# A change to a kernel

A Trainium2 kernel in Tile. Each change is traced through the code before it is run; then its result is given, and at the end why.

## The inputs

From the reference program:

~~~python
D_MODEL = 1024
BATCH = 1
SEQ = 1024
DEPTH = 1
CHUNK = 64
EPS = 1e-6
GDN_HEADS = 4
GDN_DK = 128
GDN_DV = 128
GDN_CONV = 4
ATT_HEADS = 8
ATT_DH = 64
ATT_BAND = 9
REL_CLIP = 128
D_FF = 2816
FFN_CONV = 3
KEY_A = GDN_HEADS * GDN_DK
VAL_A = GDN_HEADS * GDN_DV
WIDTH_B = ATT_HEADS * ATT_DH
IN_SIZES = (KEY_A, KEY_A, VAL_A, VAL_A, GDN_HEADS, GDN_HEADS,
            WIDTH_B, WIDTH_B, WIDTH_B, D_MODEL, D_MODEL)
IN_SPLITS = tuple(sum(IN_SIZES[:i + 1]) for i in range(len(IN_SIZES) - 1))
D_IN = sum(IN_SIZES)
CONV_A = 2 * KEY_A + VAL_A
kernel_name = "hybrid_gdn_bandattn_convffn"
_drawn_inputs = setup_inputs
def setup_inputs(seed: int = 0) -> dict:
    key = jax.random.key(seed)
    ks = jax.random.split(key, 20)
    f32 = jnp.float32
    nrm = lambda k, shape, s: jax.random.normal(k, shape, f32) * s
    gain = lambda k, shape: 1.0 + 0.02 * jax.random.normal(k, shape, f32)
    dt = jnp.exp(jax.random.uniform(ks[4], (DEPTH, GDN_HEADS), f32, np.log(1e-3), np.log(1e-1)))
    return {
        "x": nrm(ks[0], (BATCH, SEQ, D_MODEL), 1.0),
        "norm_mix_w": gain(ks[1], (DEPTH, D_MODEL)),
        "w_in": nrm(ks[2], (DEPTH, D_MODEL, D_IN), D_MODEL ** -0.5),
        "conv_qkv_w": nrm(ks[3], (DEPTH, GDN_CONV, CONV_A), GDN_CONV ** -0.5),
        "a_log": jnp.log(jax.random.uniform(ks[5], (DEPTH, GDN_HEADS), f32, 1.0, 16.0)),
        "dt_bias": dt + jnp.log(-jnp.expm1(-dt)),
        "gdn_norm_w": gain(ks[6], (DEPTH, GDN_DV)),
        "w_branch_a": nrm(ks[7], (DEPTH, VAL_A, D_MODEL), VAL_A ** -0.5),
        "w_branch_b": nrm(ks[8], (DEPTH, WIDTH_B, D_MODEL), WIDTH_B ** -0.5),
        "rel_bias": nrm(ks[9], (DEPTH, ATT_HEADS, 2 * REL_CLIP + 1), 0.5),
        "w_out": nrm(ks[10], (DEPTH, D_MODEL, D_MODEL), D_MODEL ** -0.5),
        "norm_ffn_w": gain(ks[11], (DEPTH, D_MODEL)),
        "w_up": nrm(ks[12], (DEPTH, D_MODEL, 2 * D_FF), D_MODEL ** -0.5),
        "conv_ffn_w": nrm(ks[13], (DEPTH, FFN_CONV, 2 * D_FF), FFN_CONV ** -0.5),
        "conv_ffn_b": nrm(ks[14], (DEPTH, 2 * D_FF), 0.02),
        "w_down": nrm(ks[15], (DEPTH, D_FF, D_MODEL), D_FF ** -0.5),
        "norm_final_w": gain(ks[16], (D_MODEL,)),
    }
def setup_inputs(seed=0):
    import zlib
    import numpy as np
    out = dict(_drawn_inputs(seed))
    spreads = {}
    factors = {'norm_mix_w': 4.481,
     'gdn_norm_w': 7.719,
     'norm_ffn_w': 13.458,
     'conv_ffn_b': 13.927,
     'norm_final_w': 8.202,
     'rel_bias': 3.069}
    for name, (base, spread) in spreads.items():
        noise = np.random.default_rng([zlib.crc32(name.encode()), seed]).standard_normal(out[name].shape)
        drawn = base * np.exp(spread * noise) if base else spread * noise
        out[name] = __import__('jax').numpy.asarray(drawn.astype(out[name].dtype))
    for name, factor in factors.items():
        out[name] = (out[name] * factor).astype(out[name].dtype)
    return out
~~~

## The kernel

This version passes the check below. Parts that the changes do not touch are left out, as marked.

~~~python
import itertools
import concourse.bass as bass
import concourse.tile as tile
from concourse import bass_utils, mybir
from concourse._compat import with_exitstack
from contextlib import ExitStack
F32 = mybir.dt.float32
F32R = mybir.dt.float32r
AF = mybir.ActivationFunctionType
ALU = mybir.AluOpType
AX = mybir.AxisListType
PSUM = bass.MemoryType.PSUM
DRAM = bass.MemoryType.DRAM
P = 128
D = 1024
KT = D // P
T = 1024
NT = T // P
HN = 512
CH = 64
GH = 4
AH = 8
FF = 2816
FT = FF // P
EPS = 1e-6
NEG = -1.0e30
# ... lines 27 to 29 left out
OUT = (0, 3, 5, 3, 8)
APP = (10, 10, 10, 2)
APK = (7, 4, 3, None)
QN = (7, 3, 4, 5)
PR0 = 1
GFILL = (4, 4, 5, 5, 4)
PRI = 4000
AHEAD = 2
BAND = 640
@with_exitstack
def hybrid_kernel(ctx: ExitStack, tc: tile.TileContext, a):
    nc = tc.nc
    last = {}
    def mm(*args, **kw):
        last["mm"] = nc.tensor.matmul(*args, **kw).ins
    def behind(key="mm"):
        return tc.issue_after(last[key])
    cst = ctx.enter_context(tc.tile_pool(name="cst", bufs=1))
    wst = ctx.enter_context(tc.tile_pool(name="wst", bufs=2))
    sml = ctx.enter_context(tc.tile_pool(name="sml", bufs=8))
    stg = ctx.enter_context(tc.tile_pool(name="stg", bufs=2))
    bigx = ExitStack()
    big = bigx.enter_context(tc.tile_pool(name="big", bufs=1))
    dp = ctx.enter_context(tc.tile_pool(name="dp", bufs=1, space=DRAM))
    BH = big.tile([P, KT, T], F32R, name="BH")
    BL = big.tile([P, KT, T], F32R, name="BL")
    ident = cst.tile([P, P], F32, name="ident")
    mhalf = cst.tile([P, 16], F32, name="mhalf")
    nc.vector.memset(mhalf, -0.5)
    ones = cst.tile([P, 1], F32, name="ones")
    nc.vector.memset(ones, 1.0)
    def rsqrt(out, in_):
        n = in_.shape[-1]
        nc.gpsimd.tensor_tensor(out=out, in0=in_, in1=mhalf[:, 0:n], op=ALU.pow)
    def split(src, hi, lo, eng=None):
        nc.scalar.copy(hi, src)
        (eng or nc.gpsimd).tensor_tensor(out=lo, in0=src, in1=hi.bitcast(F32), op=ALU.subtract)
    def load_w(src, eng=None):
        nk = src.shape[1]
        raw = wst.tile([P, nk, P], F32, tag="raw", name="wraw")
        nc.sync.dma_start(raw, src)
        hi = wst.tile([P, nk, P], F32R, tag="hi", name="whi")
        lo = wst.tile([P, nk, P], F32R, tag="lo", name="wlo")
        split(raw, hi, lo, eng)
        return hi, lo
    def proj_into(ps, w, xh, xl, nk, e):
        wh, wl = w
        s = slice(e * HN, (e + 1) * HN)
        for k in range(nk):
            mm(ps[:, s], wh[:, k, :], xh[:, k, s], start=k == 0, stop=False)
            mm(ps[:, s], wh[:, k, :], xl[:, k, s], start=False, stop=False)
            mm(ps[:, s], wl[:, k, :], xh[:, k, s], start=False, stop=k == nk - 1)
    def proj(pool, w, xh, xl, nk):
        wh, wl = w
        ps = pool.tile([P, T], F32, tag="mm", name="psproj")
        for k in range(nk):
            for w_, x_, st, sp in ((wh, xh, k == 0, False), (wh, xl, False, False), (wl, xh, False, k == nk - 1)):
                for e in range(2):
                    s = slice(e * HN, (e + 1) * HN)
                    mm(ps[:, s], w_[:, k, :], x_[:, k, s], start=st, stop=sp)
        return ps
    def xs(x, k, s):
        return x[k][:, s] if isinstance(x, list) else x[:, k, s]
    side = []
    at = {}
    def proj_half(w, xh, xl, nk, e, ps=None):
        wh, wl = w
        if ps is None:
            ps = psP.tile([P, HN], F32, tag="p", name="psph")
# ... lines 99 to 109 left out
    def norm_tile(t, xt, wb, pool, psum, tag):
        junk = pool.tile([P, D], F32, tag="nh", name="junk")
        ssq = sml.tile([P, 1], F32, tag="ssq", name="ssq")
        nc.scalar.activation(junk, xt, AF.Square, accum_out=ssq)
        ms = sml.tile([P, 1], F32, tag="ms", name="ms")
        nc.vector.tensor_scalar(out=ms, in0=ssq, scalar1=1.0 / D, scalar2=EPS, op0=ALU.mult, op1=ALU.add)
        rs = sml.tile([P, 1], F32, tag="rs", name="rs")
        rsqrt(rs, ms)
        ht = pool.tile([P, D], F32, tag="nh", name="ht")
        nc.vector.scalar_tensor_tensor(out=ht, in0=xt, scalar=rs, in1=wb, op0=ALU.mult, op1=ALU.mult)
        s = slice(t * P, (t + 1) * P)
        for e in range(2):
            ps = psum.tile([P, HN], F32, tag=tag, name="pst")
# ... lines 123 to 130 left out
    psP = psx.enter_context(tc.tile_pool(name="psP", bufs=2, space=PSUM))
    psy = ExitStack()
    psa = psy.enter_context(tc.tile_pool(name="psa", bufs=3, space=PSUM))
    psc = psy.enter_context(tc.tile_pool(name="psc", bufs=3, space=PSUM))
    dO = dp.tile([GH, P, T], F32, name="dO")
    dG = dp.tile([2 * KT, P, T], F32, name="dG")
    def gate(i):
        w = load_w(a["w_tiles"][4 * GH + 12 + i])
        gt = stg.tile([P, T], F32, tag="gt", name="gt")
        for e in range(2):
            ps, s = proj_half(w, BH, BL, KT, e)
            nc.vector.tensor_mul(gt[:, s], ps, rb[:, s])
            nc.scalar.activation(gt[:, s], gt[:, s], AF.Tanh, scale=0.5)
            if e == 0:
                yield
        nc.sync.dma_start(dG[i], gt)
        yield
    gates = itertools.chain.from_iterable(gate(i) for i in range(2 * KT))
    def weave(main, fill, n_main, n_fill):
        done = 0
        for i, _ in enumerate(main):
            while done * n_main < (i + 1) * n_fill:
                next(fill, None)
                done += 1
        for _ in fill:
            pass
    gx = ExitStack()
    gw = gx.enter_context(tc.tile_pool(name="gw", bufs=1, reuse_waits="tile"))
    gp = gx.enter_context(tc.tile_pool(name="gp", bufs=1, reuse_waits="tile"))
    gc = gx.enter_context(tc.tile_pool(name="gc", bufs=1, reuse_waits="tile"))
    gd = gx.enter_context(tc.tile_pool(name="gd", bufs=2, space=DRAM))
    ones2 = gc.tile([P, P], F32, name="ones2")
    nc.vector.memset(ones2, 1.0)
    prm = gc.tile([P, 129], F32, name="prm")
    nc.sync.dma_start(prm, a["prm"])
    nw = prm[:, 49:57]
    rb = cst.tile([P, T], F32, name="rb")
    ws = []
    def first_split(e, step, wk=None):
        s = slice(e * HN, (e + 1) * HN)
        for q in range(2):
            xT = gp.tile([P, 4, HN], F32, tag="WQ", name="xT", bufs=3)
# ... lines 173 to 182 left out
    def first_rms(e):
        s = slice(e * HN, (e + 1) * HN)
        psr = psa.tile([P, HN], F32, tag="a", name="psrb")
        for i in range(4):
            xt = gp.tile([P, D], F32, tag=("Kd", "U")[i % 2], name="xt", bufs=2)
            nc.sync.dma_start(xt, a["x"][(4 * e + i) * P:(4 * e + i + 1) * P, :])
            ssq = sml.tile([P, 1], F32, tag="ssq", name="ssq")
            nc.scalar.activation(xt, xt, AF.Square, accum_out=ssq)
            ms = sml.tile([P, 1], F32, tag="ms", name="ms")
            nc.vector.tensor_scalar(out=ms, in0=ssq, scalar1=1.0 / D, scalar2=EPS, op0=ALU.mult, op1=ALU.add)
            rs = sml.tile([P, 1], F32, tag="rs", name="rs")
            rsqrt(rs, ms)
            dg = gp.tile([P, P], F32, tag=("Zt", "tmp", "Z11", "B1")[i], name="dg")
# ... lines 196 to 198 left out
    wraw = wst.tile([P, KT, P], F32, tag="raw", name="wraw")
    whi = wst.tile([P, KT, P], F32R, tag="hi", name="whi")
    wlo = wst.tile([P, KT, P], F32R, tag="lo", name="wlo")
    def first_w(k0, k1):
        k = slice(k0, k1)
        nc.sync.dma_start(wraw[:, k], a["w_tiles"][GH][:, k])
        split(wraw[:, k], whi[:, k], wlo[:, k], nc.vector)
# ... lines 206 to 211 left out
    wba2 = gp.tile([P, KT, 32], F32R, tag="mb", name="wba2")
# ... lines 213 to 222 left out
    wraw, whi, wlo = (gw.tile([P, KT, P], dt, tag=tg, name="wv") for dt, tg in ((F32, "sq"), (F32R, "nKs"), (F32R, "Vs")))
# ... lines 224 to 228 left out
    cm = gp.tile([P, 640], F32, tag="O", name="cm")
# ... lines 230 to 232 left out
    cn = gc.tile([P, 384], F32, name="cn")
# ... lines 234 to 236 left out
    baf = gp.tile([P, T], F32, tag="zs", name="baf")
    def ba_half(e):
        s = slice(e * HN, (e + 1) * HN)
        psb = psc.tile([P, HN], F32, tag="c", name="psba")
        for k in range(KT):
            mm(psb[0:32], wba2[:, k, :], BH[:, k, s], start=k == 0, stop=False)
            mm(psb[0:32], wba2[:, k, :], BL[:, k, s], start=False, stop=k == KT - 1)
        nc.vector.tensor_mul(baf[0:32, s], psb[0:32], rb[0:32, s])
    fold = gc.tile([32, 8], F32, name="fold")
    nc.sync.dma_start(fold, a["fold"])
    def decays():
        psg = psa.tile([P, HN], F32, tag="a", name="psbat")
# ... lines 249 to 251 left out
        beta = gc.tile([P, NT, GH], F32, name="beta")
# ... lines 253 to 255 left out
        tt = gc.tile([P, NT, GH], F32, name="tt")
        nc.vector.tensor_tensor(out=tt, in0=bav[:, :, GH:8], in1=dtb.unsqueeze(1).broadcast_to([P, NT, GH]), op=ALU.add)
        mx = gc.tile([P, NT, GH], F32, name="mx")
        nc.vector.tensor_scalar_max(mx, tt, 0.0)
        na = gc.tile([P, NT, GH], F32, name="na")
        nc.vector.scalar_tensor_tensor(out=na, in0=mx, scalar=-2.0, in1=tt, op0=ALU.mult, op1=ALU.add)
        y = gc.tile([P, NT, GH], F32, name="y")
        nc.scalar.activation(y, na, AF.Exp)
        u1 = gc.tile([P, NT, GH], F32, name="u1")
        nc.vector.tensor_scalar_add(u1, y, 1.0)
        lnu = gc.tile([P, NT, GH], F32, name="lnu")
        nc.scalar.activation(lnu, u1, AF.Ln)
        dl = gc.tile([P, NT, GH], F32, name="dl")
        nc.vector.scalar_tensor_tensor(out=dl, in0=u1, scalar=-1.0, in1=y, op0=ALU.add, op1=ALU.subtract)
        ru = gc.tile([P, NT, GH], F32, name="ru")
# ... lines 271 to 274 left out
        g = gc.tile([P, NT, GH], F32, name="g")
        nc.vector.tensor_tensor(out=g, in0=lnu, in1=nea.unsqueeze(1).broadcast_to([P, NT, GH]), op=ALU.mult)
        ghi = gc.tile([P, NT, GH], F32R, name="ghi")
        glo = gc.tile([P, NT, GH], F32R, name="glo")
        split(g, ghi, glo)
        mleR = gc.tile([P, P], F32R, name="mleR")
        nc.scalar.copy(mleR, mle)
        mgtR = gc.tile([P, P], F32R, name="mgtR")
        nc.scalar.copy(mgtR, mgt)
        psd = psa.tile([P, HN], F32, tag="a", name="psdec")
# ... lines 285 to 287 left out
        eg = gc.tile([P, 5, NT, GH], F32, name="eg")
        nc.scalar.activation(eg.rearrange("p f n h -> p (f n h)"), psd[:, 0:160], AF.Exp)
        neg0 = gc.tile([P, NT, GH], F32, name="neg0")
        nc.vector.tensor_scalar_mul(neg0, eg[:, 0], -1.0)
        ngt64 = gc.tile([P, CH], F32, name="ngt64")
# ... lines 293 to 296 left out
    for i in range(2):
        t_ = gp.tile([P, NT, P], F32, name=f"ptA{i}")
        nc.gpsimd.memset(t_, 0.0)
        ptA.append(t_)
    for i in range(1):
        t_ = gp.tile([P, NT, P], F32, name=f"zt{i}")
        nc.gpsimd.memset(t_, 0.0)
        zts.append(t_)
    def bc3(ap, n):
        return ap.unsqueeze(2).broadcast_to([P, NT, n])
    def conv_silu(ti, out, w=None, ps0=None):
        w = w or load_w(a["w_tiles"][ti])
        tail = sml.tile([P, 4], F32, tag="tail", name="tail")
        for e in range(2):
            ps, s = proj_half(w, BH, BL, KT, e, ps0 and ps0(e))
            u = gw.tile([P, 4 + HN], F32, tag="u", name="u", bufs=2)
# ... lines 313 to 319 left out
            acc = gw.tile([P, HN], F32, tag="acc", name="acc", bufs=2)
# ... lines 321 to 324 left out
            th = gw.tile([P, HN], F32, tag="th", name="th", bufs=2)
# ... lines 326 to 332 left out
    def gdn_qkv(h, w=(None, None, None), ps0=None):
        WQ = gp.tile([P, NT, 256], F32, tag="WQ", name="WQ", bufs=3)
        kf = gw.tile([P, T], F32, tag="kf", name="kf")
        vf = gw.tile([P, T], F32, tag="vf", name="vf")
        return {"h": h, "WQ": WQ, "kf": kf, "vf": vf}, [
            conv_silu(GH + h, lambda e, s: kf[:, s], w[0]),
            conv_silu(h, lambda e, s: WQ[:, 4 * e:4 * e + 4, 64:192], w[1]),
            conv_silu(2 * GH + h, lambda e, s: vf[:, s], w[2], ps0)]
    def gdn_prep(c):
# ... lines 342 to 345 left out
        for m_, n_ in zip(m64, ("gs", "gi")):
            gh = gp.tile([P, NT, CH], F32R, tag="gmh", name=n_ + "h")
            gl = gp.tile([P, NT, CH], F32R, tag="gml", name=n_ + "l")
# ... lines 349 to 352 left out
        nKs = gw.tile([P, NT, P], F32, tag="nKs", name="nKs")
        Kd = gp.tile([P, NT, P], F32, tag="Kd", name="Kd", bufs=2)
        Vs = gw.tile([P, NT, P], F32, tag="Vs", name="Vs")
        ssk = gp.tile([P, NT], F32, tag="ssk", name="ssk", bufs=2)
        rk = gp.tile([P, NT], F32, tag="rk", name="rk", bufs=2)
        bv = gp.tile([P, NT], F32, tag="bv", name="bv", bufs=2)
        nb = gp.tile([P, NT], F32, tag="nb", name="nb", bufs=2)
        nks = gp.tile([P, NT], F32, tag="nks", name="nks", bufs=2)
        jk = gp.tile([P, P], F32, tag="jk", name="jk")
        pks = []
        for e in range(2):
            psk = psa.tile([P, HN], F32, tag="a", name="psk")
# ... lines 365 to 379 left out
    def gdn_prep2(c):
        h, WQ, kf, vf, nKs, Vs, nks, bv, nb, gms, m64 = (c[n] for n in ("h", "WQ", "kf", "vf", "nKs", "Vs", "nks", "bv", "nb", "gms", "m64"))
        for e in range(2):
            psv = psa.tile([P, HN], F32, tag="a", name="psv")
# ... lines 384 to 387 left out
        psd = psa.tile([P, HN], F32, tag="a", name="psd")
        mm(psd, mleR, gms[0][0], start=True, stop=False)
        mm(psd, mleR, gms[0][1], start=False, stop=True)
        decb = gp.tile([P, NT, CH], F32, tag="decb", name="decb")
        nc.scalar.activation(decb.rearrange("p n j -> p (n j)"), psd, AF.Exp)
        mb = gp.tile([P, NT, CH], F32, tag="mb", name="mb")
        nc.gpsimd.tensor_tensor(out=mb, in0=ngt64.unsqueeze(1).broadcast_to([P, NT, CH]), in1=bc3(nb, CH), op=ALU.mult)
        psd2 = psa.tile([P, HN], F32, tag="a", name="psd2")
        mm(psd2, mgtR, gms[1][0], start=True, stop=False)
        mm(psd2, mgtR, gms[1][1], start=False, stop=True)
        decT = gp.tile([P, NT, CH], F32, tag="decT", name="decT")
        nc.scalar.activation(decT.rearrange("p n j -> p (n j)"), psd2, AF.Exp)
        nc.vector.tensor_tensor(out=decT, in0=decT, in1=m64[1], op=ALU.mult)
        psG = psa.tile([P, HN], F32, tag="a", name="psG")
# ... lines 402 to 405 left out
        nL = gp.tile([P, NT, CH], F32, tag="nL", name="nL")
        nc.vector.tensor_tensor(out=nL, in0=psG.rearrange("p (n j) -> p n j", j=CH), in1=decb, op=ALU.mult)
        nc.gpsimd.tensor_tensor(out=nL, in0=nL, in1=mb, op=ALU.mult)
        dL = gd.tile([4, NT, 32, 32], F32, tag="dL", name="dL")
# ... lines 410 to 412 left out
        Lr = gp.tile([P, 32, 32], F32, tag="Lr", name="Lr")
        nc.sync.dma_start(Lr, bass.AP(tensor=dL.tensor, offset=dL.offset, ap=[[1024, 32], [0, 4], [1, 1024]]))
        c.update(decT=decT, nL=nL, Lr=Lr)
        psQ = psa.tile([P, HN], F32, tag="a", name="psQ")
# ... lines 417 to 429 left out
    def gdn_solve_start(c):
        Zt = gp.tile([P, 8, 32], F32, tag="Zt", name="Zt")
        tmp = gp.tile([P, 8, 32], F32, tag="tmp", name="tmp")
        nc.vector.tensor_copy(tmp, E8)
        nc.vector.tensor_copy(Zt[:, :, 0:1], E8[:, :, 0:1])
        c.update(Zt=Zt, tmp=tmp)
        solve_step(c, 1)
    def solve_step(c, i):
        Zt, tmp, Lr = c["Zt"], c["tmp"], c["Lr"]
        nc.vector.tensor_tensor(out=tmp[:, :, 0:i], in0=Zt[:, :, 0:i],
                                in1=Lr[:, i:i + 1, 0:i].broadcast_to([P, 8, i]), op=ALU.mult)
        nc.vector.tensor_reduce(out=Zt[:, :, i:i + 1], in_=tmp[:, :, 0:i + 1], axis=AX.X, op=ALU.add)
    def gdn_solve(c):
        for i in range(2, 32):
            solve_step(c, i)
        Zt = c["Zt"]
        dZ = gd.tile([4, NT, 32, 32], F32, tag="dZ", name="dZ")
        nc.sync.dma_start(bass.AP(tensor=dZ.tensor, offset=dZ.offset, ap=[[256, P], [1, 256]]),
                          Zt.rearrange("p a c -> p (a c)"))
        zt = zts[0]
        for b in range(4):
            r = slice(b * 32, (b + 1) * 32)
            nc.sync.dma_start(zt[r, :, r], dZ[b].rearrange("n a c -> a n c"))
    def gdn_apply(c):
        nL, zt = c["nL"], zts[0]
        Z11 = gp.tile([P, NT, 32], F32, tag="Z11", name="Z11")
        psx1 = psa.tile([P, HN], F32, tag="a", name="psB1")
        B1 = gp.tile([P, NT, 32], F32, tag="B1", name="B1")
        psx2 = psa.tile([P, HN], F32, tag="a", name="psZ21")
# ... lines 459 to 469 left out
        U = gp.tile([P, NT, P], F32, tag="U", name="U", bufs=2)
        for q in range(2):
            n = slice(4 * q, 4 * q + 4)
            psW = psa.tile([P, HN], F32, tag="a", name="psW")
# ... lines 474 to 478 left out
            psU = psa.tile([P, HN], F32, tag="a", name="psU")
# ... lines 480 to 483 left out
    def gdn_chain(c):
        h, WQ, U, Kd, pt = c["h"], c["WQ"], c["U"], c["Kd"], c["pt"]
        O = gp.tile([P, NT, P], F32, tag="O", name="O")
        c["O"] = O
        S = gp.tile([P, P], F32, tag="S", name="S", bufs=3)
        nc.vector.memset(S, 0.0)
        for p in range(NT):
            for e in range(2):
                r = slice(e * CH, (e + 1) * CH)
                rx = slice((1 - e) * CH, (2 - e) * CH)
                ps = psc.tile([P, P], F32, tag="c", name="psws")
# ... lines 495 to 497 left out
                ps2 = psc.tile([P, P], F32, tag="c", name="pss")
                mm(ps2, Kd[r, p, :], U[r, p, :], start=True, stop=True)
                S2 = gp.tile([P, P], F32, tag="S", name="S", bufs=3)
                last["dve"] = nc.vector.scalar_tensor_tensor(out=S2, in0=S, scalar=eg[:, 3 + e, p, h:h + 1], in1=ps2,
                                                             op0=ALU.mult, op1=ALU.add).ins
                S = S2
            ps3 = psc.tile([P, P], F32, tag="c", name="pso")
# ... lines 505 to 507 left out
    def gdn_z(c):
        h = c["h"]
        w = load_w(a["w_tiles"][3 * GH + h])
        zs = gp.tile([P, T], F32, tag="zs", name="zs")
        for e in range(2):
            ps, s = proj_half(w, BH, BL, KT, e)
            th = gw.tile([P, HN], F32, tag="th", name="zth", bufs=2)
            nc.vector.tensor_mul(zs[:, s], ps, rb[:, s])
            nc.scalar.activation(th, zs[:, s], AF.Tanh, scale=0.5)
            nc.vector.scalar_tensor_tensor(out=zs[:, s], in0=th, scalar=1.0, in1=zs[:, s], op0=ALU.add, op1=ALU.mult)
            yield
        c["zs"] = zs
    def gdn_qnorm(c):
        sqq = gw.tile([P, NT, P], F32, tag="sq", name="sqq")
        nc.scalar.activation(sqq, c["WQ"][:, :, 64:192], AF.Square)
        psn = psc.tile([P, 8], F32, tag="c", name="psn")
        for p in range(NT):
            side.append(lambda p=p: mm(psn[:, p:p + 1], sqq[:, p, :], ones, start=True, stop=True))
        c["psn"] = psn
    def gdn_qnorm2(c):
        psn = c["psn"]
        sx = gp.tile([P, NT], F32, tag="sx", name="sx", bufs=2)
        for e in range(2):
            nc.scalar.copy(sx[(1 - e) * CH:(2 - e) * CH], psn[e * CH:(e + 1) * CH])
        c["sx"] = sx
    def gdn_rms(c):
        O, sx = c["O"], c["sx"]
        sq = gp.tile([P, NT], F32, tag="sqo", name="sqo", bufs=2)
        jk = gp.tile([P, P], F32, tag="jk", name="jk")
# ... lines 537 to 539 left out
        m = gp.tile([P, NT], F32, tag="mo", name="mo", bufs=2)
        nc.vector.tensor_add(m, sq, sx)
        nc.vector.tensor_scalar_mul(m, m, 1.0 / 128.0)
        r = gp.tile([P, NT], F32, tag="ro", name="ro", bufs=2)
# ... lines 544 to 546 left out
    def gdn_out(c):
        h, O, zs = c["h"], c["O"], c["zs"]
        oaT = stg.tile([P, T], F32, tag="gt", name="oaT")
        for q in range(2):
            ps = psc.tile([P, HN], F32, tag="c", name="psoT")
# ... lines 552 to 561 left out
    c, steps = gdn_qkv(0, ws, lambda e: psc.tile([P, HN], F32, tag="c", name="psph"))
# ... lines 563 to 609 left out
                def apply(c=cs[h + 1]):
                    with tc.high_priority(offset=PRI), behind():
                        gdn_apply(c)
# ... lines 613 to 636 left out
    psS = psz.enter_context(tc.tile_pool(name="psS", bufs=2, space=PSUM, reuse_waits="tile"))
    psT = psz.enter_context(tc.tile_pool(name="psT", bufs=2, space=PSUM, reuse_waits="tile"))
    obx = ExitStack()
    obp2 = obx.enter_context(tc.tile_pool(name="obp2", bufs=1, side="right"))
    obT = obp2.tile([P, 4, T], F32, name="obT")
    ax = ExitStack()
    ap_ = ax.enter_context(tc.tile_pool(name="ap", bufs=1, reuse_waits="tile"))
    aq1 = ax.enter_context(tc.tile_pool(name="aq1", bufs=1, reuse_waits="tile"))
    aqx = ExitStack()
    aq0 = aqx.enter_context(tc.tile_pool(name="aq0", bufs=1, side="right", reuse_waits="tile"))
    PT = []
    for i in range(2):
        ph = ap_.tile([P, 6, 256], F32R, name=f"PTh{i}")
        pl = ap_.tile([P, 6, 256], F32R, name=f"PTl{i}")
# ... lines 651 to 655 left out
    def att_qkv(pr, c):
        c["pr"] = pr
        aq = (aq0, aq1)[pr % 2]
        Q = [aq.tile([P, T], F32R, tag=f"Q{j}", name=f"Q{j}") for j in range(2)]
        Kh = [aq.tile([P, T], F32R, tag=f"Kh{j}", name=f"Kh{j}") for j in range(2)]
        Kl = aq.tile([P, T], F32R, tag="Kl", name="Kl")
        V = aq.tile([P, NT, 256], F32R, tag="V", name="V")
        Vb = V.bitcast(F32)
        vT = [None, None]
        def scaled(w, e):
            ps, s = proj_half(w, BH, BL, KT, e)
            u = ap_.tile([P, HN], F32, tag="u", name="u", bufs=3)
            nc.vector.tensor_mul(u, ps, rb[:, s])
            return u, s
        def q_half(w, e):
            ps, s = scaled(w, e)
            for j in range(2):
                r = slice(j * 64, (j + 1) * 64)
                x = slice((1 - j) * 64, (2 - j) * 64)
                nc.scalar.activation(Q[j][r, s], ps[r], AF.Copy, scale=0.125)
                nc.vector.scalar_tensor_tensor(out=Q[j][x, s], in0=ps[r], scalar=0.125, in1=Q[j].bitcast(F32)[r, s],
                                               op0=ALU.mult, op1=ALU.subtract)
        def k_half(w, e):
            ps, s = scaled(w, e)
            for j in range(2):
                r = slice(j * 64, (j + 1) * 64)
                x = slice((1 - j) * 64, (2 - j) * 64)
                nc.scalar.copy(Kh[j][r, s], ps[r])
                nc.scalar.copy(Kh[j][x, s], ps[r])
                nc.vector.tensor_tensor(out=Kl[r, s], in0=ps[r], in1=Kh[j].bitcast(F32)[r, s], op=ALU.subtract)
        def v_half(e):
            ps = psP.tile([P, HN], F32, tag="p", name="psvt")
            for t in range(4):
                nc.tensor.transpose(out=ps[:, t * P:(t + 1) * P], in_=vT[e][:, t * P:(t + 1) * P],
                                    identity=ident)
            pv = ps.rearrange("p (n j d) -> p n j d", j=2, d=64)
            n = slice(4 * e, 4 * e + 4)
            for j in range(2):
                nc.scalar.copy(V[:, n, j * 192:j * 192 + 64], pv[:, :, j, :])
                nc.vector.tensor_tensor(out=V[:, n, 64 + j * 64:128 + j * 64], in0=pv[:, :, j, :],
                                        in1=Vb[:, n, j * 192:j * 192 + 64], op=ALU.subtract)
# ... lines 697 to 713 left out
    def att_head(c, j):
        pr = c["pr"]
        h = 2 * pr + j
        Q, Kh, Kl, V = c["Q"][j], c["Kh"][j], c["Kl"], c["V"]
        own = slice(j * 64, (j + 1) * 64)
        bias = ap_.tile([P, BAND], F32, tag="bias", name="bias", bufs=2)
# ... lines 720 to 722 left out
        def scores(t):
# ... lines 724 to 727 left out
            pss = psS.tile([P, T], F32, tag="s", name="pss")
# ... lines 729 to 736 left out
            Sb = ap_.tile([P, BAND], F32, tag="Sb", name="Sb", bufs=4)
            st_ = sml.tile([P, 4], F32, tag="ast", name="ast")
# ... lines 739 to 746 left out
        def weighted(t, Sb, nk, k0):
# ... lines 748 to 750 left out
            for i0 in range(0, nk, 3):
                m = min(3, nk - i0)
                psp = psT.tile([P, 384], F32, tag="t", name="psp")
# ... lines 754 to 761 left out
        def values(gq):
            ph, pl = PT[gq % 2]
            f = 6 - min(2 * gq + 2, 6)
            pso = psT.tile([P, 256], F32, tag="t", name="pso")
            for s in range(f, 6):
                v = V[:, 2 * gq - 4 + s, j * P:(j + 1) * P]
                mm(pso, v, ph[:, s, :], start=s == f, stop=False)
                mm(pso, v, pl[:, s, :], start=False, stop=s == 5)
            cor = ap_.tile([P, 256], F32, tag="cor", name="cor")
            oth = slice((1 - j) * 64, (2 - j) * 64)
            nc.scalar.copy(cor[own], pso[oth])
            nc.vector.tensor_add(obT[own, pr, gq * 256:(gq + 1) * 256], pso[own], cor[own])
# ... lines 774 to 778 left out
        def turn():
            w, x, v = todo.pop(0)
            w(x)
            if v:
                pv.append(v)
            elif pv:
                pv.pop(0)()
# ... lines 786 to 797 left out
    def load_oa(k, pool):
        oh.append(pool.tile([P, T], F32R, name=f"oh{k}"))
        ol.append(pool.tile([P, T], F32R, name=f"ol{k}"))
        oaT = stg.tile([P, T], F32, tag="gt", name="oaT")
        nc.sync.dma_start(oaT, dO[k])
        split(oaT, oh[k], ol[k], nc.vector)
    c = {}
    for _ in att_qkv(0, c):
        pass
    for pr in range(4):
        if pr == 3:
            aqx.close()
            mwa = mws.enter_context(tc.tile_pool(name="mwa", bufs=1, side="right", reuse_waits="tile"))
# ... lines 811 to 818 left out
    wo1 = wop.enter_context(tc.tile_pool(name="wo1", bufs=1, reuse_waits="tile"))
    def load_wout(k, pool):
        raw = wst.tile([P, KT, P], F32, tag="raw", name="woraw")
        nc.sync.dma_start(raw.rearrange("p k c -> p (k c)"), a["w_out"][k * P:(k + 1) * P, :])
        hi = pool.tile([P, D], F32R, name=f"woh{k}")
        lo = pool.tile([P, D], F32R, name=f"wol{k}")
        split(raw.rearrange("p k c -> p (k c)"), hi, lo, nc.vector)
        return hi, lo
    mwx = ExitStack()
    mw = mwx.enter_context(tc.tile_pool(name="mw", bufs=1, reuse_waits="tile"))
    gtp = mwx.enter_context(tc.tile_pool(name="gtp", bufs=4, reuse_waits="tile"))
    load_oa(3, mw)
    bh = [mw.tile([P, T], F32R, name=f"bh{k}") for k in range(4)]
    bl = [mw.tile([P, T], F32R, name=f"bl{k}") for k in range(4)]
# ... lines 833 to 835 left out
    for o in range(KT):
        wa = load_w(a["w_ba_t"][o])
        wb_ = load_w(a["w_bb_t"][o])
        for e in range(2):
            ta = gtp.tile([P, HN], F32, tag="gt", name="ta")
            nc.sync.dma_start(ta, dG[o][:, e * HN:(e + 1) * HN])
            tb = gtp.tile([P, HN], F32, tag="gt", name="tb")
# ... lines 843 to 854 left out
    stp = ctx.enter_context(tc.tile_pool(name="stp", bufs=1, side="right", reuse_waits="tile"))
    xox = ExitStack()
    xo = xox.enter_context(tc.tile_pool(name="xo", bufs=1, side="right", reuse_waits="tile"))
    XT = [[xo.tile([P, 4, HN], F32R, name=f"XT{n}{x}") for x in "hl"] for n in (1, 2, 3)]
    wo2 = wop.enter_context(tc.tile_pool(name="wo2", bufs=1, reuse_waits="tile"))
# ... lines 860 to 863 left out
    psF = ctx.enter_context(tc.tile_pool(name="psF", bufs=8, space=PSUM, reuse_waits="tile"))
    h0, h1 = slice(0, HN), slice(HN, T)
    k0, k1 = slice(0, 4), slice(4, 8)
    dX = dp.tile([NT, P, D], F32, name="dX")
    nc.sync.dma_start(rb, a["norm_ffn_w"].partition_broadcast(P))
    def ps_tile(name):
        return psF.tile([P, HN], F32, tag="mm", name=name)
    def out_tile(t):
        xt = stg.tile([P, D], F32, tag="gt", name="xt2")
        nc.sync.dma_start(xt, a["x"][t * P:(t + 1) * P, :])
        s = slice(t * P, (t + 1) * P)
        for es in (h0, h1):
            ps = ps_tile("psout")
            for k in range(KT):
                for l_, i, st_, sp in ((BH, 0, k == 0, False), (BH, 1, False, False), (BL, 0, False, k == KT - 1)):
                    mm(ps, l_[:, k, s], wout[k][i][:, es], start=st_, stop=sp)
            nc.vector.scalar_tensor_tensor(out=xt[:, es], in0=ps, scalar=0.5, in1=xt[:, es], op0=ALU.mult, op1=ALU.add)
        nc.sync.dma_start(dX[t], xt)
        return xt
    hfs = {}
    def norm_operands_(t, xt, pool, tag):
        ht = pool.tile([P, D], F32, tag=tag, name="ht", bufs=4 if tag == "y" else 2)
        ssq = sml.tile([P, 1], F32, tag="ssq", name="ssq")
        nc.scalar.activation(ht, xt, AF.Square, accum_out=ssq)
        ms = sml.tile([P, 1], F32, tag="ms", name="ms")
        nc.vector.tensor_scalar(out=ms, in0=ssq, scalar1=1.0 / D, scalar2=EPS, op0=ALU.mult, op1=ALU.add)
        rs = sml.tile([P, 1], F32, tag="rs", name="rs")
# ... lines 891 to 901 left out
        if t < 4:
            hf = wst.tile([P, KT, P], F32, tag="lo", name="hf")
# ... lines 904 to 912 left out
        tf = pool.tile([P, KT, P], F32, tag=tag, name="tf", bufs=4 if tag == "y" else 2)
# ... lines 914 to 925 left out
    def norm_operands(t, xt, pool, tag, by_steps=False):
        steps = norm_operands_(t, xt, pool, tag)
        if by_steps:
            return steps
        for _ in steps:
            pass
    Xb = {"B11": (BH[:, k0, h0], BL[:, k0, h0]), "B21": (BH[:, k1, h0], BL[:, k1, h0]),
          "B22": (BH[:, k1, h1], BL[:, k1, h1]), "T4": (BH[:, k0, h1], BL[:, k0, h1])}
    for i, n in enumerate(("T1", "T2", "T3")):
        Xb[n] = (XT[i][0], XT[i][1])
    def up_load(n, q=None):
        pool, tag = (fw, "raw2") if n % 2 else (wst, "raw")
        raw = []
        for i in (fs[n], FT + fs[n]):
            r = pool.tile([P, KT, P], F32, tag=tag, name="wraw", bufs=2)
            (q or nc.sync).dma_start(r, a["w_up"][i])
            raw.append(r)
        return {"raw": raw}
    def up_gates(o, act, eng, pool=None):
        if pool:
            gh, gl = (pool.tile([P, KT, P], F32R, tag="y", name=n_, bufs=4) for n_ in ("gh", "gl"))
        else:
            gh, gl = (wst.tile([P, KT, P], F32R, tag=t_, name=n_) for t_, n_ in (("hi", "gh"), ("lo", "gl")))
        o.update(A11=(gh[:, k0], gl[:, k0]), A12=(gh[:, k1], gl[:, k1]))
        for i, ks in enumerate((k0, k1)):
            if pool or not i:
                c_ = ks if pool else slice(0, KT)
                act.copy(gh[:, c_], o["raw"][0][:, c_])
            eng.tensor_tensor(out=gl[:, ks], in0=o["raw"][0][:, ks], in1=gh.bitcast(F32)[:, ks], op=ALU.subtract)
            yield
    def up_operands(o, act, eng):
        g, u = o["raw"]
        a11, a12, a21, a22 = g[:, k0], g[:, k1], u[:, k0], u[:, k1]
        tt = eng.tensor_tensor
        def high(name, src):
            hi = fw.tile([P, 4, P], F32R, tag="oh", name="oh", bufs=10)
            lo = fw.tile([P, 4, P], F32R, tag="ol", name="ol", bufs=10)
            act.copy(hi, src)
            o[name] = (hi, lo)
        def low(name, src):
            hi, lo = o[name]
            tt(out=lo, in0=src, in1=hi.bitcast(F32), op=ALU.subtract)
# ... lines 968 to 971 left out
        next(gates, None)
        yield
        high("S3", a11)
        yield
        high("S1", a21)
        low("S1", a21)
        tt(out=a21, in0=a22, in1=a11, op=ALU.subtract)
        low("S3", a11)
        yield
        high("S2", a21)
        low("S2", a21)
        tt(out=a12, in0=a12, in1=a21, op=ALU.subtract)
        yield
        high("A22", a22)
        low("A22", a22)
        yield
        high("S4", a12)
        low("S4", a12)
        yield
    def up_mm(ps, w, x, start):
        (wh, wl), (xh, xl) = w, Xb[x]
        kw = {"skip_group_check": not start}
        for k in range(4):
            i = nc.tensor.matmul(ps, wh[:, k], xh[:, k], start=start and k == 0, stop=False, **kw)
            if k == 0:
                tc.keep_in_program_order(i)
            mm(ps, wh[:, k], xl[:, k], start=False, stop=False, **kw)
            mm(ps, wl[:, k], xh[:, k], start=False, stop=k == 3, **kw)
    class Pinned:
        def __init__(self, eng):
            self.eng = eng
        def __getattr__(self, name):
            f = getattr(self.eng, name)
            return lambda *args, **kw: tc.keep_in_program_order(f(*args, **kw))
    V, S, G, Q = Pinned(nc.vector), Pinned(nc.scalar), Pinned(nc.gpsimd), Pinned(nc.sync)
    cf = stp.tile([P, 2 * FT, 3], F32, name="cf", bufs=1)
    nc.sync.dma_start(cf, a["conv_ffn"])
    nc.vector.tensor_scalar_mul(cf[:, 0:FT, :], cf[:, 0:FT, :], 0.5)
    bf = stp.tile([P, 2 * FT], F32, name="bf", bufs=1)
    nc.sync.dma_start(bf, a["conv_ffn_b"])
    nc.vector.tensor_scalar_mul(bf[:, 0:FT], bf[:, 0:FT], 0.5)
    class Pair:
        def __init__(self, n, o):
            self.f, self.o = fs[n], o
        def P1(self):
            self.pa = ps_tile("pa")
            up_mm(self.pa, self.o["A11"], "B11", True)
        def keep(self, act):
            self.p1 = stp.tile([P, HN], F32, tag="p1", name="p1", bufs=2)
            act.copy(self.p1, self.pa)
        def P2(self, alone=False):
            if alone:
                self.pa = ps_tile("pa")
            up_mm(self.pa, self.o["A12"], "B21", alone)
        def sum_pa(self):
            V.tensor_tensor(out=self.pa, in0=self.pa, in1=self.p1, op=ALU.add)
        def P5(self):
            self.pc = ps_tile("pc")
            up_mm(self.pc, self.o["S1"], "T1", True)
        def sum_q(self):
            self.q = stp.tile([P, HN], F32, tag="q", name="q", bufs=2)
            V.tensor_tensor(out=self.q, in0=self.pc, in1=self.p1, op=ALU.add)
        def P6(self):
            self.pb = ps_tile("pb")
            up_mm(self.pb, self.o["S2"], "T2", True)
        def sum_pc(self):
            V.tensor_tensor(out=self.pc, in0=self.pb, in1=self.q, op=ALU.add)
        def P7(self):
            up_mm(self.pb, self.o["S3"], "T3", False)
        def sum_pd(self):
            self.pd = ps_tile("pd")
            V.tensor_tensor(out=self.pd, in0=self.pb, in1=self.q, op=ALU.add)
        def P3(self):
            up_mm(self.pc, self.o["S4"], "B22", False)
        def P4(self):
            up_mm(self.pb, self.o["A22"], "T4", False)
        def sum_pb(self):
            V.tensor_tensor(out=self.pb, in0=self.pb, in1=self.p1, op=ALU.add)
        def first_tap(self, i, y, ps, e):
            S.activation(y[:, e * HN:(e + 1) * HN], ps, AF.Identity, scale=cf[:, i, 2:3], bias=bf[:, i:i + 1])
        def taps(self, i, y, ps, e):
            for d in (1, 2):
                o = e * HN + d
                V.scalar_tensor_tensor(out=y[:, o:o + HN - d], in0=ps[:, 0:HN - d], scalar=cf[:, i, 2 - d:3 - d],
                                       in1=y[:, o:o + HN - d], op0=ALU.mult, op1=ALU.add)
        def border(self, i, y, ps):
            for d in (1, 2):
                V.scalar_tensor_tensor(out=y[:, HN:HN + d], in0=ps[:, HN - d:HN], scalar=cf[:, i, 2 - d:3 - d],
                                       in1=y[:, HN:HN + d], op0=ALU.mult, op1=ALU.add)
        def gate_a(self):
            self.yg = stg.tile([P, T], F32, tag="gt", name="yg")
            self.first_tap(self.f, self.yg, self.pa, 0)
            self.taps(self.f, self.yg, self.pa, 0)
        def gate_c(self):
            self.first_tap(self.f, self.yg, self.pc, 1)
        def gate_c2(self):
            self.border(self.f, self.yg, self.pa)
            self.taps(self.f, self.yg, self.pc, 1)
        def tanh(self):
            self.th = stg.tile([P, T], F32, tag="gt", name="thf")
            S.activation(self.th, self.yg, AF.Tanh)
        def gate(self):
            V.scalar_tensor_tensor(out=self.yg, in0=self.th, scalar=1.0, in1=self.yg, op0=ALU.add, op1=ALU.mult)
        def up_d(self):
            self.yu = fw.tile([P, T], F32, tag="y", name="yu", bufs=4)
            self.first_tap(FT + self.f, self.yu, self.pd, 1)
        def up_d2(self):
            self.taps(FT + self.f, self.yu, self.pd, 1)
        def up_b(self):
            self.first_tap(FT + self.f, self.yu, self.pb, 0)
            self.taps(FT + self.f, self.yu, self.pb, 0)
            self.border(FT + self.f, self.yu, self.pb)
        def mul(self):
            V.tensor_mul(self.yu, self.yg, self.yu)
    order = [t for i in range(4) for t in (i, i + 4)]
    FH = FT // 2
    fs = [f for i in range(FH) for f in (i, i + FH)]
    dA = dp.tile([7, FH, P, HN], F32, name="dA")
# ... lines 1090 to 1100 left out
    fw = fx.enter_context(tc.tile_pool(name="fw", bufs=1, reuse_waits="tile"))
# ... lines 1102 to 1110 left out
    for _ in up_gates(o1, S, V, fw):
        pass
    prs[1].P1()
    hf = hfs.pop(3)
    tf = fw.tile([P, KT, P], F32, tag="y", name="tf", bufs=4)
    s, c = slice(T - P, T), slice(HN - P, HN)
    def sub(out, x, y):
        V.tensor_tensor(out=out, in0=x, in1=y, op=ALU.subtract)
    def vsplit(src, hi, lo):
        S.copy(hi, src)
        sub(lo, src, hi.bitcast(F32))
# ... lines 1122 to 1135 left out
    for _ in steps:
        pass
    steps = up_operands(o1, S, G)
    for _ in range(3):
        next(steps)
    def a_stores(y0, y1, i):
        Q.dma_start(dA[0, i], y0[:, h0])
        Q.dma_start(dA[1:3, i].rearrange("s p t -> p s t"), y1.rearrange("p (s t) -> p s t", s=2))
    def a_sums(y0, y1, i):
        V.tensor_tensor(out=y1[:, h1], in0=y0[:, h1], in1=y1[:, h1], op=ALU.add)
        yield
        V.tensor_tensor(out=y0[:, h1], in0=y0[:, h0], in1=y0[:, h1], op=ALU.subtract)
        V.tensor_tensor(out=y0[:, h0], in0=y1[:, h1], in1=y0[:, h0], op=ALU.subtract)
        V.tensor_tensor(out=y1[:, h0], in0=y1[:, h0], in1=y0[:, h0], op=ALU.subtract)
        Q.dma_start(dA[3:5, i].rearrange("s p t -> p s t"), y0.rearrange("p (s t) -> p s t", s=2))
        Q.dma_start(dA[5:7, i].rearrange("s p t -> p s t"), y1.rearrange("p (s t) -> p s t", s=2))
# ... lines 1152 to 1172 left out
    p.gate_c2()
    p.tanh()
    p.P4()
    for _ in steps:
        pass
    nxt = up_load(2, Q)
    steps = up_operands(nxt, S, G)
    next(steps)
    p.sum_pb()
    p.gate()
    next(steps)
    r.P7()
# ... lines 1185 to 1191 left out
    for _ in steps:
        pass
    ys.append(p.yu)
    after = up_load(3, Q)
    sums = iter(())
    for n in range(2, FT):
        p, o = r, nxt
        r = Pair(n, o)
        more = n + 1 < FT
        nxt = after
        steps = up_operands(nxt, S, G) if more else iter(())
# ... lines 1203 to 1209 left out
        next(steps, None)
        p.tanh()
        r.P6()
        r.sum_q()
        p.gate()
        next(sums, None)
        next(steps, None)
        p.P4()
        r.sum_pc()
        next(sums, None)
        r.P2()
        next(steps, None)
# ... lines 1222 to 1227 left out
        next(steps, None)
        if n + 2 < FT:
            after = up_load(n + 2, Q)
        ys.append(p.yu)
        if len(ys) == 2:
            a_stores(*ys, p.f - FH)
            sums = a_sums(*ys, p.f - FH)
            ys = []
        r.sum_pd()
# ... lines 1237 to 1242 left out
    fr = ctx.enter_context(tc.tile_pool(name="fr", bufs=1, side="right", reuse_waits="tile"))
    ring = {}
    whs = [fr.tile([P, HN], F32R, name=f"wdh{i}") for i in range(5)]
    wls = [fr.tile([P, HN], F32R, name=f"wdl{i}") for i in range(5)]
    W11 = [fr.tile([P, HN], F32, tag=f"W11_{f}", name=f"W11_{f}") for f in range(FH)]
    W12, W22, W21 = [], [], []
    NS = len(plan) * FH
    def w_src(name, f):
        r, c = {"W11": (f, 0), "W12": (f, 1), "W22": (FH + f, 1), "W21": (FH + f, 0)}[name]
        return a["w_down"][r * P:(r + 1) * P, c * HN:(c + 1) * HN]
    def a_load(k):
        raw = wst.tile([P, 2, HN], F32, tag="raw", name="araw")
        for j in range(min(2, NS - 2 * k)):
            pi, f = divmod(2 * k + j, FH)
            Q.dma_start(raw[:, j], dA[plan[pi][1], f])
        ring[k] = raw
    opa, opw = {}, {}
    def w_block(s):
        q, f = plan[s // FH][0], s % FH
        return {"P1": W11, "P3": W22, "P7": W22, "P2": W21}.get(q, W12)[f]
    def w_sum(s):
        q, f = plan[s // FH][0], s % FH
        x = {"P5": lambda: (W12[f], W11[f]),
             "P6": lambda: (W22[f], W12[f]),
             "P7": lambda: (W12[f], W11[f]),
             "P4": lambda: (W21[f], W12[f])}
        if q in x:
            x, y = x[q]()
            V.tensor_tensor(out=w_block(s), in0=x, in1=y, op=ALU.subtract)
    def prep(k):
        n = min(2, NS - 2 * k)
        raw = ring.pop(k)
        if n == 2:
            ah = wst.tile([P, 2, HN], F32R, tag="hi", name="ah")
            al = wst.tile([P, 2, HN], F32R, tag="lo", name="al")
        else:
            ah = fr.tile([P, 1, HN], F32R, tag="W11_0", name="ah")
            al = fr.tile([P, 1, HN], F32R, tag="W11_1", name="al")
        S.copy(ah[:, 0:n], raw[:, 0:n])
        (V if k % 2 and plan[2 * k // FH][0] in ("P5", "P6", "P7", "P4") else G).tensor_tensor(
            out=al[:, 0:n], in0=raw[:, 0:n], in1=ah.bitcast(F32)[:, 0:n], op=ALU.subtract)
        for s in range(2 * k + 2, min(2 * k + 4, NS)):
            w_sum(s)
        for j in range(n):
            s = 2 * k + j
            w, wh = w_block(s), whs[s % 5]
            S.copy(wh, w)
        for j in range(n):
            s = 2 * k + j
            w, wh, wl = w_block(s), whs[s % 5], wls[s % 5]
            V.tensor_tensor(out=wl, in0=w, in1=wh.bitcast(F32), op=ALU.subtract)
            opa[s] = (ah, al, j)
            opw[s] = (wh, wl)
    def down_mm(ps, s, t, start, stop, es=slice(0, HN), **kw):
        ah, al, j = opa[s]
        wh, wl = opw[s]
        ts = slice(t * P, (t + 1) * P)
        mm(ps, ah[:, j, ts], wh[:, es], start=start, stop=False, **kw)
        mm(ps, ah[:, j, ts], wl[:, es], start=False, stop=False, **kw)
        i = nc.tensor.matmul(ps, al[:, j, ts], wh[:, es], start=False, stop=stop, **kw)
        return i
    acc = [None, None]
    evac = []
    def evacuate(i, th_, dh, u):
        v = x2[4 * th_ + i][:, dh * HN:(dh + 1) * HN]
        V.tensor_tensor(out=v, in0=u, in1=v, op=ALU.add)
    def down_step(s):
        pi, f = divmod(s, FH)
        q, ai, ac, first, dest = plan[pi]
        if f == 0 and first:
            acc[ac] = [ps_tile("psd") for _ in range(4)]
        for t in range(4):
            i = down_mm(acc[ac][t], s, t, first and f == 0, f == FH - 1 or (q == "P4" and f == FH - 4),
                        skip_group_check=not first)
            if t == 0:
                tc.keep_in_program_order(i)
        if f == FH - 1:
            evac.extend((i, th_, dh, acc[ac][i]) for th_, dh in dest for i in range(4))
# ... lines 1321 to 1336 left out
    down_step(1)
    p.tanh()
    p.gate()
    prep(2)
    p.up_b()
    p.mul()
    a_load(3)
    a_stores(ys[0], p.yu, FH - 1)
    a_load(4)
    down_step(2)
    down_step(3)
    prep(3)
    for _ in a_sums(ys[0], p.yu, FH - 1):
        pass
    fx.close()
    bigx.close()
    fd = ctx.enter_context(tc.tile_pool(name="fd", bufs=1, reuse_waits="tile"))
    W12.extend(fd.tile([P, HN], F32, name=f"W12_{f}") for f in range(FH))
    x2 = [fd.tile([P, D], F32, name=f"x2_{t}") for t in range(NT)]
    W22.extend(fd.tile([P, HN], F32, name=f"W22_{f}") for f in range(FH))
    W21.extend(fd.tile([P, HN], F32, name=f"W21_{f}") for f in range(FH))
    wn = fd.tile([P, D], F32, name="wn")
# ... lines 1359 to 1369 left out
    def final(t, ssqs):
        ms = sml.tile([P, 1], F32, tag="ms", name="msf")
        V.tensor_scalar(out=ms, in0=ssqs[0], scalar1=1.0 / D, scalar2=EPS, op0=ALU.mult, op1=ALU.add)
        for i, q_ in enumerate(ssqs[1:]):
            m2 = fd.tile([P, 1], F32, tag=f"ms{i}", name="msf", bufs=4)
            V.scalar_tensor_tensor(out=m2, in0=q_, scalar=1.0 / D, in1=ms, op0=ALU.mult, op1=ALU.add)
            ms = m2
        rs = sml.tile([P, 1], F32, tag="rs", name="rsf")
        G.tensor_tensor(out=rs, in0=ms, in1=mhalf[:, 0:1], op=ALU.pow)
        return rs
    s0s, ots = [], []
    jk = fd.tile([P, D], F32, name="jk")
    def early_steps():
        for t in range(4, NT):
            s0 = fd.tile([P, 1], F32, tag="ssq0", name="ssqf", bufs=4)
            S.activation(jk[:, h1], x2[t][:, h1], AF.Square, accum_out=s0)
            s0s.append(s0)
            ot = fd.tile([P, D], F32, tag="ot2", name="ot", bufs=4)
            G.tensor_mul(ot[:, h1], x2[t][:, h1], wn[:, h1])
            ots.append(ot)
            yield
    def norm_steps():
        ssq, rs = {}, {}
        for i in range(6):
            if i < 4:
                ssq[i] = sml.tile([P, 1], F32, tag="ssq", name="ssqf")
# ... lines 1396 to 1398 left out
            if i >= 2:
                t = i - 2
                ot = fd.tile([P, D], F32, tag="ot", name="ot", bufs=2)
                V.scalar_tensor_tensor(out=ot, in0=x2[t], scalar=rs[t], in1=wn, op0=ALU.mult, op1=ALU.mult)
                Q.dma_start(a["out"][t * P:(t + 1) * P, :], ot)
            yield
    normed = iter(())
    TAIL = NS - 3
# ... lines 1407 to 1417 left out
        for _ in range(min(3, len(evac))):
# ... lines 1419 to 1423 left out
        for _ in range(2):
# ... lines 1425 to 1427 left out
    for _ in normed:
        pass
    t = NT - 1
    V.tensor_tensor(out=x2[t][:, h0], in0=acc[0][3], in1=x2[t][:, h0], op=ALU.add)
    def finish(i, rs):
        t, ot = 4 + i, ots[i]
        S.activation(ot[:, h1], ot[:, h1], AF.Copy, scale=rs)
        V.scalar_tensor_tensor(out=ot[:, h0], in0=x2[t][:, h0], scalar=rs, in1=wn[:, h0], op0=ALU.mult, op1=ALU.mult)
        for e in (h1, h0):
            Q.dma_start(a["out"][t * P:(t + 1) * P, e], ot[:, e])
    ssqs = [[s0] for s0 in s0s]
    rss = {}
    for i in range(4):
        t = 4 + i
        for ci, es in enumerate((h0,) if i < 3 else (slice(0, 256), slice(256, HN))):
# ... lines 1443 to 1447 left out
            s1 = fd.tile([P, 1], F32, tag=f"ssq1{ci}", name="ssqf", bufs=4)
# ... lines 1449 to 1462 left out
    def col_tiles(w):
        k, n = w.shape
        return np.ascontiguousarray(w.reshape(k // P, P, n // P, P).transpose(2, 1, 0, 3))
# ... lines 1466 to 1489 left out
    gt = same & (i[:, None] > i[None, :])
# ... lines 1491 to 1498 left out
def kernel(**inputs):
    import concourse.bacc as bacc
    nc = bacc.Bacc("TRN2", target_bir_lowering=False, num_devices=1,
                   dynamic_dma_scratch_size=1024)
    arrays = layout(inputs)
    a = {n: nc.dram_tensor(n, v.shape, mybir.dt.from_np(v.dtype), kind="ExternalInput").ap() for n, v in arrays.items()}
    a["out"] = nc.dram_tensor("out_0_dram", (T, D), F32, kind="ExternalOutput").ap()
    with tile.TileContext(nc) as tc:
        hybrid_kernel(tc, a)
    r = bass_utils.run_bass_kernel_spmd(nc, [arrays], core_ids=[0])
    return r.results[0]["out_0_dram"].reshape(1, T, D)
~~~

## The check

Each version is built for the chip and then run in the instruction-level simulator with its race detector on. The run must end, and the outputs must be finite and agree with the reference within bounds. A version can fail by a data race, a semaphore race, a deadlock, NaN or inf, wrong values, a read of memory that it has not written, or a refusal by the build. The simulator fills memory that was never written with NaN and refuses most reads of bytes that still belong to an earlier tile. Tile gives a tile its slot at its first write; tiles of one tag take their slots in the order in which the code first writes them, while other ready work may be reordered; a deadlock over slots is found when the kernel is built.

## Change 1, to the kernel above

~~~diff
--- before.py
+++ after.py
@@ -1004,10 +1004,10 @@
             f = getattr(self.eng, name)
             return lambda *args, **kw: tc.keep_in_program_order(f(*args, **kw))
     V, S, G, Q = Pinned(nc.vector), Pinned(nc.scalar), Pinned(nc.gpsimd), Pinned(nc.sync)
-    cf = stp.tile([P, 2 * FT, 3], F32, name="cf", bufs=1)
+    cb = stp.tile([P, 256], F32, name="cb", bufs=1)
+    cf, bf = cb[:, 0:6 * FT].rearrange("p (f j) -> p f j", j=3), cb[:, 6 * FT:8 * FT]
     nc.sync.dma_start(cf, a["conv_ffn"])
     nc.vector.tensor_scalar_mul(cf[:, 0:FT, :], cf[:, 0:FT, :], 0.5)
-    bf = stp.tile([P, 2 * FT], F32, name="bf", bufs=1)
     nc.sync.dma_start(bf, a["conv_ffn_b"])
     nc.vector.tensor_scalar_mul(bf[:, 0:FT], bf[:, 0:FT], 0.5)
     class Pair:
@@ -1067,11 +1067,14 @@
         def gate_c2(self):
             self.border(self.f, self.yg, self.pa)
             self.taps(self.f, self.yg, self.pc, 1)
+        def halves(self):
+            return ((self.pa, h0), (self.pc, h1))
         def tanh(self):
-            self.th = stg.tile([P, T], F32, tag="gt", name="thf")
-            S.activation(self.th, self.yg, AF.Tanh)
+            for ps, e in self.halves():
+                S.activation(ps, self.yg[:, e], AF.Tanh)
         def gate(self):
-            V.scalar_tensor_tensor(out=self.yg, in0=self.th, scalar=1.0, in1=self.yg, op0=ALU.add, op1=ALU.mult)
+            for ps, e in self.halves():
+                V.scalar_tensor_tensor(out=ps, in0=ps, scalar=1.0, in1=self.yg[:, e], op0=ALU.add, op1=ALU.mult)
         def up_d(self):
             self.yu = fw.tile([P, T], F32, tag="y", name="yu", bufs=4)
             self.first_tap(FT + self.f, self.yu, self.pd, 1)
@@ -1082,7 +1085,8 @@
             self.taps(FT + self.f, self.yu, self.pb, 0)
             self.border(FT + self.f, self.yu, self.pb)
         def mul(self):
-            V.tensor_mul(self.yu, self.yg, self.yu)
+            for ps, e in self.halves():
+                V.tensor_tensor(out=self.yu[:, e], in0=ps, in1=self.yu[:, e], op=ALU.mult)
     order = [t for i in range(4) for t in (i, i + 4)]
     FH = FT // 2
     fs = [f for i in range(FH) for f in (i, i + FH)]
@@ -1145,7 +1149,9 @@
         V.tensor_tensor(out=y1[:, h1], in0=y0[:, h1], in1=y1[:, h1], op=ALU.add)
         yield
         V.tensor_tensor(out=y0[:, h1], in0=y0[:, h0], in1=y0[:, h1], op=ALU.subtract)
+        yield
         V.tensor_tensor(out=y0[:, h0], in0=y1[:, h1], in1=y0[:, h0], op=ALU.subtract)
+        yield
         V.tensor_tensor(out=y1[:, h0], in0=y1[:, h0], in1=y0[:, h0], op=ALU.subtract)
         Q.dma_start(dA[3:5, i].rearrange("s p t -> p s t"), y0.rearrange("p (s t) -> p s t", s=2))
         Q.dma_start(dA[5:7, i].rearrange("s p t -> p s t"), y1.rearrange("p (s t) -> p s t", s=2))
@@ -1207,11 +1213,11 @@
         r.P5()
         r.keep(S)
         p.gate_c2()
+        p.tanh()
         next(steps, None)
-        p.tanh()
+        p.gate()
         r.P6()
         r.sum_q()
-        p.gate()
         next(sums, None)
         next(steps, None)
         p.P4()
~~~

### Trace

1. The diff, hunk by hunk.
 - `cf` [P,44,3] and `bf` [P,44] become views of one `stp` tile `cb` [P,256] F32: columns 0:132 and 132:176.
 - `tanh` no longer takes a `stg` tile of tag "gt". It writes `self.pa` and `self.pc`, tiles of `psF` tag "mm" (8 slots, one bank each).
 - `gate` works in place in those two banks, and `yg` is left unmodified.
 - `mul` reads the two banks and `yu`, and writes `yu`.
 - `a_sums` gains two yields, so it has three yields and four segments.
 - In the loop, `p.tanh()` moves before a `next(steps, None)`, and `p.gate()` moves before `r.P6()`.

2. `cb` views. FT = 22, so 6*FT = 132 = 44*3 and 8*FT = 176 <= 256. The load into `cf` precedes its scaling, and the load into `bf` precedes its scaling; both go through the one tile under the new names. Columns 176:256 are not read by any printed line. `scale=cf[:, i, 2:3]` and `bias=bf[:, i:i+1]` are still [P,1] operands at 4-byte offsets. Closed by the bounds.

3. Space. Can 1024 bytes in place of 528 + 176 overflow the partition? The gate/up phase holds:
 - `big`: 65536;
 - `fw`: raw2 8192, oh 20480, ol 20480, y 16384, together 65536;
 - `xo`: 6*8192 = 49152;
 - `wst`: 24576;
 - `stg`: 8192;
 - `stp`: p1 and q 8192, plus `cb` 1024;
 - `cst`: 512 + 64 + 32 + 4096 = 4704;
 - `sml`: five printed tags, 8 slots each at a padded 32 bytes, 1280.

 The sum is 228192. The Trainium skill's SBUF page gives 224 KiB = 229376 active; with `dynamic_dma_scratch_size=1024` taken as the per-partition carveout, 228352 remain. The printed tiles fit by at most 160 bytes. The padded growth is 1024 - (544 + 192) = 288. Unprinted tags could alter this, so the space question stays a risk rather than a finding.

4. Operand legality. `S.activation(ps, self.yg[:, e], AF.Tanh)` writes fp32 to PSUM from SBUF. `gate` has in0 in PSUM, in1 in SBUF, output fp32 in PSUM. `mul` has in0 in PSUM and in1 in SBUF. The Trainium skill's PSUM page allows VectorE one tensor input from PSUM and requires 4-byte writes; each instruction keeps both rules.

5. Is `pa` or `pc` overwritten while still needed? `border` reads `ps[:, HN - d:HN]` of `pa`, and `taps` reads `pc`, both inside `gate_c2`. In the prologue and the loop, `gate_c2` stands before `tanh`. The tail's `gate_c2` is not printed; the old whole-`yg` tanh needed it earlier too. The later matmuls P4 and P7 go to `pb`, not to `pa` or `pc`. `r.P2` writes r's own `pa`. No printed reader of the old contents comes after `tanh`, and Tile orders tanh, gate and mul through the shared banks.

6. PSUM slots. A pair takes pa, pc, pb, pd in turn. In a middle trip, n = 10, p (pair 9) holds four and r (pair 10) takes four: eight. The ninth is P1 of pair 11 in trip 11, after pair 9's product, since `ys.append(p.yu)` in trip 10 consumes the finished `yu`. In the tail the last pair holds four and `acc[ac] = [ps_tile("psd") for _ in range(4)]` takes four. The demand is exactly eight, with no wait on an instruction placed later in the printed order. `p.mul()` in the loop is left out, so its exact line is not seen.

7. Moved instructions. VectorE now runs `gate` before `sum_q`. `gate` waits for ScalarE's `tanh`, which waits for `gate_c2`, already earlier on VectorE. `tanh` now precedes the ScalarE copies of that `next(steps)`, so it waits on fewer things. The positions of `steps` relative to P6, P4 and P2 are unchanged. No cycle arises. ScalarE on `pc` beside VectorE on `pa` is two different banks.

8. The `stg` "gt" slots. Each pair now takes only `yg`. With two slots, p's `yg` and r's `yg` can both live. The last read of `yg` is now `gate`, earlier than before. This closes.

9. The generator `a_sums`. Segments: (1) y1[h1] sum; (2) y0[h1] difference; (3) y0[h0] difference; (4) y1[h0] difference and the two stores into `dA[3:5, i]` and `dA[5:7, i]`. Four calls of `next` are needed to reach the stores. The old form needed two.
 - `ys` holds one tile before the loop. Trip n = 2 appends pair 1, stores, and creates `sums` for i = 0.
 - Trip n = 3 has two printed `next(sums, None)`: segments 1 and 2. Trip n = 4 has two more: segments 3 and 4. A new generator follows at the end of trip 4. The count is exact.
 - Middle: created at n = 10, finished in n = 12, then replaced.
 - Last: `range(2, FT)` ends at 21. The final generator is created at n = 20 for pairs 18 and 19, with fs[19] = 20 and i = 20 - 11 = 9. Only trip 21 remains: two calls run segments 1 and 2. Trip 21 appends pair 20, so `len(ys)` is 1 and nothing new is created.

10. Who runs segments 3 and 4 for i = 9? After the loop the printed lines make a fresh generator, `for _ in a_sums(ys[0], p.yu, FH - 1)`, which covers i = 10 only. No printed line after the loop advances `sums`. The omitted stretches inside and after the loop could hold further calls; their content is not guessed at. The old code's two printed calls finished the generator in trip 21, so it needed no further call.

11. Consequence on the printed lines. `dA[3:7, 9]` gets no store. `a_load` reads `dA[plan[pi][1], f]` for every f of 0..10 in each plan entry. `dA` has seven planes, and the sums supply planes 3 to 6. Those reads at f = 9 meet the simulator's NaN fill. Other planes of `dA` are written, so the tile itself has a writer.

12. Weighing. The views, PSUM operands, bank reuse and reordering close. The space sum is tight but fits as printed. The leading fault is the unfinished last `a_sums`, on every schedule unless an omitted line drains it. The forecast is NaN from the unwritten planes at f = 9, with notable doubt because of the omitted lines.

Verdict before the run: it produces NaN or inf (chance of passing: 44 in 100).

### Result

The version produced NaN or inf.

~~~text
NonfiniteError: dA_7963 has 65536 nan elements, 100%
~~~

## Trying a fix

Steps 9 to 11 found this: `dA_7963` is `dA`, and 65536 = 128 * 512 is one [P, HN] block, as `a_load` reads at f = 9. Draining `sums` in the last trip supplies the stores and keeps the added yields; every earlier generator gets its four calls.

~~~diff
--- before.py
+++ after.py
@@ -1241,4 +1241,7 @@
             ys = []
         r.sum_pd()
+        if not more:
+            for _ in sums:
+                pass
         r.P3()
         r.up_d()
~~~

In trip 21 `more` is False, so segments 3 and 4 for i = 9 and their two stores are issued before the tail. The four "y" slots hold pairs 18 to 21, and the drain takes no new tile. The pinned VectorE work follows `r.sum_pd()` and waits on no later instruction. A left-out line in the tail, or wrong values that the NaN hid, remain the risk; it should pass. Chance of passing: 88 in 100.

The patched version passed the check.

The run confirms that finishing the last `sums` generator clears the NaN and passes the whole check; the patched version was not run on a chip. The patch cures the fault and keeps every hunk of the change. Going by the printed calls, it gives up spreading the last two segments of i = 9: they run together after `r.sum_pd()` in trip 21. Two further `next(sums, None)` in that trip would also supply them (not run). At the drain the "y" slots hold only pairs 18 to 20 of the four named in the try: pair 21's `yu` is first written by `r.up_d()`, after the drain.

## Why change 1 failed

The rule comes from the code: a generator runs only as far as `next` is called, and whatever stands after its last `yield` needs one call more than it has yields. In the earlier passing kernel `a_sums` had one `yield`, so the two calls of a single trip finished any generator, the last one included.

A chip would be harmed too: the blocks left without a store would hold whatever the DRAM held before, and the down projection would use them (not run).

The trace in hindsight. The real cause was reached. Steps 9 and 10 decided it, and they hold when recounted.

Step 10 left open whether a left-out line drains `sums`; the result and the repair bear out that none does so in time. Step 6 rested on unprinted lines for where `p.mul()` stands, and step 5 on the unprinted tail `gate_c2`. Step 3 left space open because of unprinted tags; the builds settle that it suffices. The simulator pass of the patched version settles steps 4 to 8 for the check only.

To carry over. When a change adds `yield` lines to a generator that a loop advances a fixed number of times per trip, count the calls left to the generator created last, and check that the stores after its final `yield` are reached before their readers.
